# Adaptive-norm column sums by selector matmul, and the reordered start of the first phase (block order, PSUM banks, queue for the small positional loads)

A Trainium2 kernel in Tile, reviewed for correctness before it was run.

## The reference

~~~python
import jax
import jax.numpy as jnp
from jax import lax
import numpy as np
D_MODEL = 1024
BATCH = 1
SEQ = 256
DEPTH = 2
N_MIXERS = 2
EPS = 1e-6
A_HEADS = 16
A_GROUPS = 4
A_HEAD_DIM = 64
A_WIDTH = A_HEADS * A_HEAD_DIM
CMP_LEN = 32
CMP_STRIDE = 16
CMP_HIDDEN = 256
SLC_LEN = 64
SLC_TOP = 16
WIN = 512
Q_BLOCK = 64
A_KV_COLS = 6 * A_GROUPS * A_HEAD_DIM
A_SPLITS = (A_WIDTH, A_WIDTH + A_KV_COLS, A_WIDTH + A_KV_COLS + 3 * A_HEADS)
A_IN_COLS = 2 * A_WIDTH + A_KV_COLS + 3 * A_HEADS
B_HEADS = 8
B_QK_DIM = 128
B_V_DIM = 256
B_WIDTH = B_HEADS * B_V_DIM
B_QK_COLS = 2 * B_HEADS * B_QK_DIM
CONV_WIDTH = 4
CHUNK = 64
B_SPLITS = (B_QK_COLS, B_QK_COLS + B_WIDTH, B_QK_COLS + B_WIDTH + B_HEADS,
            B_QK_COLS + B_WIDTH + 2 * B_HEADS, B_QK_COLS + 2 * B_WIDTH + 2 * B_HEADS)
B_IN_COLS = B_QK_COLS + 3 * B_WIDTH + 2 * B_HEADS
kernel_name = 'nsa_mlstm_hybrid_block'
def rmsnorm(x, g):
    xf = x.astype(jnp.float32)
    xf = xf * lax.rsqrt(jnp.mean(xf * xf, axis=-1, keepdims=True) + EPS)
    return xf.astype(x.dtype) * g
def alibi_slopes(n):
    return jnp.asarray(2.0 ** (-8.0 * np.arange(1, n + 1) / n), jnp.float32)
def masked_probs(s, mask):
    s = jnp.where(mask, s, -jnp.inf)
    m = jnp.max(s, axis=-1, keepdims=True)
    m = jnp.where(jnp.isfinite(m), m, 0.0)
    p = jnp.exp(s - m)
    return p / jnp.maximum(jnp.sum(p, axis=-1, keepdims=True), 1e-30)
def selection_overlap(seq):
    n_cmp = seq // CMP_STRIDE - CMP_LEN // CMP_STRIDE + 1
    n_sel = seq // SLC_LEN
    c0 = np.arange(n_cmp)[:, None] * CMP_STRIDE
    s0 = np.arange(n_sel)[None, :] * SLC_LEN
    ov = np.clip(np.minimum(c0 + CMP_LEN, s0 + SLC_LEN) - np.maximum(c0, s0), 0, None)
    return jnp.asarray(ov / CMP_LEN, jnp.float32)
def compress_tokens(kv, pe, w1, b1, w2, b2):
    B, S, G, DH = kv.shape
    r = CMP_LEN // CMP_STRIDE
    n_chunk = S // CMP_STRIDE
    n_cmp = n_chunk - r + 1
    chunks = kv.reshape(B, n_chunk, CMP_STRIDE, G, DH)
    blocks = jnp.concatenate([chunks[:, i:i + n_cmp] for i in range(r)], axis=2) + pe[:, None, :]
    flat = blocks.transpose(0, 1, 3, 2, 4).reshape(B, n_cmp, G, CMP_LEN * DH)
    return jax.nn.gelu(flat @ w1 + b1) @ w2 + b2
def nsa_mixer(h, w_in, cmp_pe, cmp_w1, cmp_b1, cmp_w2, cmp_b2, w_out):
    B, S, _ = h.shape
    G, HG, DH = A_GROUPS, A_HEADS // A_GROUPS, A_HEAD_DIM
    f32 = jnp.float32
    scale = DH ** -0.5
    slopes = alibi_slopes(A_HEADS).reshape(G, HG)
    q, kv, gate_logits, z = jnp.split(h @ w_in, A_SPLITS, axis=-1)
    q = q.reshape(B, S, G, HG, DH)
    kv = kv.reshape(B, S, 6, G, DH)
    t = jnp.arange(S)
    k_cmp = compress_tokens(kv[:, :, 0], cmp_pe[0], cmp_w1[0], cmp_b1[0], cmp_w2[0], cmp_b2[0])
    v_cmp = compress_tokens(kv[:, :, 1], cmp_pe[1], cmp_w1[1], cmp_b1[1], cmp_w2[1], cmp_b2[1])
    n_cmp = k_cmp.shape[1]
    end_c = jnp.arange(n_cmp) * CMP_STRIDE + (CMP_LEN - 1)
    dist_c = (t[:, None] - end_c[None, :]).astype(f32)
    s_cmp = jnp.einsum('bsghd,bcgd->bghsc', q, k_cmp).astype(f32) * scale - slopes[:, :, None, None] * dist_c
    p_cmp = masked_probs(s_cmp, dist_c >= 0)
    o_cmp = jnp.einsum('bghsc,bcgd->bsghd', p_cmp.astype(v_cmp.dtype), v_cmp)
    n_sel = S // SLC_LEN
    n_top = min(SLC_TOP, n_sel)
    imp = jnp.einsum('bghsc,cj->bgsj', p_cmp, selection_overlap(S))
    blk = jnp.arange(n_sel)[None, :]
    cur = (t // SLC_LEN)[:, None]
    forced = (blk == 0) | (blk == cur) | (blk == cur - 1)
    score = jnp.where(forced, jnp.inf, jnp.where(blk <= cur, imp, -jnp.inf))
    _, sel_idx = lax.top_k(score, n_top)
    k_slc = kv[:, :, 2].reshape(B, n_sel, SLC_LEN, G, DH).transpose(0, 3, 1, 2, 4)
    v_slc = kv[:, :, 3].reshape(B, n_sel, SLC_LEN, G, DH).transpose(0, 3, 1, 2, 4)
    gather = jax.vmap(jax.vmap(lambda blocks, ix: blocks[ix]))
    pad = ((0, 0), (WIN, 0), (0, 0), (0, 0))
    k_win = jnp.pad(kv[:, :, 4], pad)
    v_win = jnp.pad(kv[:, :, 5], pad)
    n_qb = S // Q_BLOCK
    q_blocks = jnp.moveaxis(q.reshape(B, n_qb, Q_BLOCK, G, HG, DH), 1, 0)
    idx_blocks = jnp.moveaxis(sel_idx.reshape(B, G, n_qb, Q_BLOCK, n_top), 2, 0)
    def query_block(args):
        j, qb, ib = args
        q0 = j * Q_BLOCK
        tq = q0 + jnp.arange(Q_BLOCK)
        ks = gather(k_slc, ib)
        vs = gather(v_slc, ib)
        key_pos = ib[..., None] * SLC_LEN + jnp.arange(SLC_LEN)
        dist = (tq[None, None, :, None, None] - key_pos).astype(f32)[:, :, None]
        s = jnp.einsum('bqghd,bgqnkd->bghqnk', qb, ks).astype(f32) * scale - slopes[None, :, :, None, None, None] * dist
        p = masked_probs(s.reshape(B, G, HG, Q_BLOCK, -1), (dist >= 0).reshape(B, G, 1, Q_BLOCK, -1))
        o_s = jnp.einsum('bghqm,bgqmd->bqghd', p.astype(vs.dtype), vs.reshape(B, G, Q_BLOCK, -1, DH))
        kw = lax.dynamic_slice_in_dim(k_win, q0, WIN + Q_BLOCK, axis=1)
        vw = lax.dynamic_slice_in_dim(v_win, q0, WIN + Q_BLOCK, axis=1)
        kpos = q0 - WIN + jnp.arange(WIN + Q_BLOCK)
        dist_w = tq[:, None] - kpos[None, :]
        mask_w = (dist_w >= 0) & (dist_w < WIN) & (kpos[None, :] >= 0)
        s = jnp.einsum('bqghd,bkgd->bghqk', qb, kw).astype(f32) * scale - slopes[None, :, :, None, None] * dist_w.astype(f32)
        p = masked_probs(s, mask_w)
        o_w = jnp.einsum('bghqk,bkgd->bqghd', p.astype(vw.dtype), vw)
        return o_s, o_w
    o_slc, o_win = lax.map(query_block, (jnp.arange(n_qb), q_blocks, idx_blocks))
    o_slc = jnp.moveaxis(o_slc, 0, 1).reshape(B, S, G, HG, DH)
    o_win = jnp.moveaxis(o_win, 0, 1).reshape(B, S, G, HG, DH)
    gates = jax.nn.sigmoid(gate_logits).reshape(B, S, 3, G, HG, 1)
    o = gates[:, :, 0] * o_cmp + gates[:, :, 1] * o_slc + gates[:, :, 2] * o_win
    y = o.reshape(B, S, A_WIDTH) * jax.nn.silu(z)
    return y @ w_out
def causal_conv(x, w, b):
    C = x.shape[-1]
    y = lax.conv_general_dilated(x, w[:, None, :], window_strides=(1,), padding=[(CONV_WIDTH - 1, 0)],
                                 dimension_numbers=('NWC', 'WIO', 'NWC'), feature_group_count=C)
    return y + b
def mlstm_chunkwise(q, k, v, i_pre, log_f):
    B, H, S, DK = q.shape
    DV = v.shape[-1]
    N, L = S // CHUNK, CHUNK
    f32 = jnp.float32
    q = q.reshape(B, H, N, L, DK)
    k = k.reshape(B, H, N, L, DK)
    v = v.reshape(B, H, N, L, DV)
    i_pre = i_pre.reshape(B, H, N, L)
    b = jnp.cumsum(log_f.reshape(B, H, N, L), axis=-1)
    g = b[..., -1]
    a = g[..., None] - b + i_pre
    m_loc = jnp.max(a, axis=-1)
    w = jnp.exp(a - m_loc[..., None])
    c_loc = jnp.einsum('bhnlk,bhnlv->bhnkv', k * w[..., None], v)
    n_loc = jnp.einsum('bhnl,bhnlk->bhnk', w, k)
    def step(carry, xs):
        c_st, n_st, m_st = carry
        c_l, n_l, m_l, g_l = xs
        m_new = jnp.maximum(g_l + m_st, m_l)
        s_old = jnp.exp(g_l + m_st - m_new)
        s_new = jnp.exp(m_l - m_new)
        c_next = s_old[..., None, None] * c_st + s_new[..., None, None] * c_l
        n_next = s_old[..., None] * n_st + s_new[..., None] * n_l
        return (c_next, n_next, m_new), (c_st, n_st, m_st)
    init = (jnp.zeros((B, H, DK, DV), f32), jnp.zeros((B, H, DK), f32), jnp.zeros((B, H), f32))
    xs = (jnp.moveaxis(c_loc, 2, 0), jnp.moveaxis(n_loc, 2, 0), jnp.moveaxis(m_loc, 2, 0), jnp.moveaxis(g, 2, 0))
    _, (c_prev, n_prev, m_prev) = lax.scan(step, init, xs)
    c_prev = jnp.moveaxis(c_prev, 0, 2)
    n_prev = jnp.moveaxis(n_prev, 0, 2)
    m_prev = jnp.moveaxis(m_prev, 0, 2)
    causal = jnp.tril(jnp.ones((L, L), bool))
    log_d = jnp.where(causal, b[..., :, None] - b[..., None, :] + i_pre[..., None, :], -jnp.inf)
    m_inter = b + m_prev[..., None]
    m_j = jnp.maximum(jnp.max(log_d, axis=-1), m_inter)
    s = jnp.einsum('bhnjk,bhnsk->bhnjs', q, k) * jnp.exp(log_d - m_j[..., None])
    w_inter = jnp.exp(m_inter - m_j)
    num = jnp.einsum('bhnjs,bhnsv->bhnjv', s, v) + w_inter[..., None] * jnp.einsum('bhnjk,bhnkv->bhnjv', q, c_prev)
    den = jnp.sum(s, axis=-1) + w_inter * jnp.einsum('bhnjk,bhnk->bhnj', q, n_prev)
    h = num / jnp.maximum(jnp.abs(den), jnp.exp(-m_j))[..., None]
    return h.reshape(B, H, S, DV)
def mlstm_mixer(h, w_in, conv_w, conv_b, gate_b, head_g, w_out):
    B, S, _ = h.shape
    H, DK, DV = B_HEADS, B_QK_DIM, B_V_DIM
    f32 = jnp.float32
    qk, v, gi, gf, og, z = jnp.split(h @ w_in, B_SPLITS, axis=-1)
    qk = jax.nn.silu(causal_conv(qk, conv_w, conv_b))
    q, k = jnp.split(qk, 2, axis=-1)
    q = q.reshape(B, S, H, DK).transpose(0, 2, 1, 3).astype(f32)
    k = k.reshape(B, S, H, DK).transpose(0, 2, 1, 3).astype(f32) * (DK ** -0.5)
    v = v.reshape(B, S, H, DV).transpose(0, 2, 1, 3).astype(f32)
    i_pre = (gi + gate_b[0]).astype(f32).transpose(0, 2, 1)
    log_f = jax.nn.log_sigmoid((gf + gate_b[1]).astype(f32)).transpose(0, 2, 1)
    hh = mlstm_chunkwise(q, k, v, i_pre, log_f)
    hh = hh * lax.rsqrt(jnp.mean(hh * hh, axis=-1, keepdims=True) + EPS)
    hh = hh.transpose(0, 2, 1, 3).reshape(B, S, B_WIDTH).astype(h.dtype) * head_g
    y = jax.nn.sigmoid(og) * hh * jax.nn.silu(z)
    return y @ w_out
def setup_inputs(seed: int = 0) -> dict:
    key = jax.random.key(seed)
    ks = jax.random.split(key, 20)
    D = D_MODEL
    n_a = (DEPTH + 1) // 2
    n_b = DEPTH // 2
    def nrm(k, shape, s):
        return jax.random.normal(k, shape, jnp.float32) * s
    x = nrm(ks[0], (BATCH, SEQ, D), 1.0)
    c = nrm(ks[1], (BATCH, D), 1.0)
    ada_w = nrm(ks[2], (DEPTH, D, 3 * D), 0.3 * D ** -0.5)
    ada_b = nrm(ks[3], (DEPTH, 3 * D), 0.01)
    norm_g = 1.0 + nrm(ks[4], (DEPTH, D), 0.02)
    final_g = 1.0 + nrm(ks[5], (D,), 0.02)
    a_w_in = nrm(ks[6], (n_a, D, A_IN_COLS), D ** -0.5)
    a_cmp_pe = nrm(ks[7], (n_a, 2, CMP_LEN, A_HEAD_DIM), 0.1)
    a_cmp_w1 = nrm(ks[8], (n_a, 2, CMP_LEN * A_HEAD_DIM, CMP_HIDDEN), (CMP_LEN * A_HEAD_DIM) ** -0.5)
    a_cmp_b1 = nrm(ks[9], (n_a, 2, CMP_HIDDEN), 0.01)
    a_cmp_w2 = nrm(ks[10], (n_a, 2, CMP_HIDDEN, A_HEAD_DIM), CMP_HIDDEN ** -0.5)
    a_cmp_b2 = nrm(ks[11], (n_a, 2, A_HEAD_DIM), 0.01)
    a_w_out = nrm(ks[12], (n_a, A_WIDTH, D), A_WIDTH ** -0.5)
    b_w_in = nrm(ks[13], (n_b, D, B_IN_COLS), D ** -0.5)
    b_conv_w = nrm(ks[14], (n_b, CONV_WIDTH, B_QK_COLS), CONV_WIDTH ** -0.5)
    b_conv_b = nrm(ks[15], (n_b, B_QK_COLS), 0.01)
    b_i_bias = nrm(ks[16], (n_b, B_HEADS), 0.1)
    b_f_bias = jnp.linspace(3.0, 6.0, B_HEADS, dtype=jnp.float32)[None, :] + nrm(ks[17], (n_b, B_HEADS), 0.1)
    b_gate_b = jnp.stack([b_i_bias, b_f_bias], axis=1)
    b_head_g = 1.0 + nrm(ks[18], (n_b, B_WIDTH), 0.02)
    b_w_out = nrm(ks[19], (n_b, B_WIDTH, D), B_WIDTH ** -0.5)
    return {'x': x, 'c': c, 'ada_w': ada_w, 'ada_b': ada_b, 'norm_g': norm_g, 'final_g': final_g,
            'a_w_in': a_w_in, 'a_cmp_pe': a_cmp_pe, 'a_cmp_w1': a_cmp_w1, 'a_cmp_b1': a_cmp_b1,
            'a_cmp_w2': a_cmp_w2, 'a_cmp_b2': a_cmp_b2, 'a_w_out': a_w_out,
            'b_w_in': b_w_in, 'b_conv_w': b_conv_w, 'b_conv_b': b_conv_b, 'b_gate_b': b_gate_b,
            'b_head_g': b_head_g, 'b_w_out': b_w_out}
def reference(x, c, ada_w, ada_b, norm_g, final_g,
              a_w_in, a_cmp_pe, a_cmp_w1, a_cmp_b1, a_cmp_w2, a_cmp_b2, a_w_out,
              b_w_in, b_conv_w, b_conv_b, b_gate_b, b_head_g, b_w_out):
    for i in range(DEPTH):
        shift, scale, gate = jnp.split(c @ ada_w[i] + ada_b[i], 3, axis=-1)
        h = rmsnorm(x, norm_g[i]) * (1.0 + scale[:, None, :]) + shift[:, None, :]
        li = i // N_MIXERS
        if i % N_MIXERS == 0:
            y = nsa_mixer(h, a_w_in[li], a_cmp_pe[li], a_cmp_w1[li], a_cmp_b1[li],
                          a_cmp_w2[li], a_cmp_b2[li], a_w_out[li])
        else:
            y = mlstm_mixer(h, b_w_in[li], b_conv_w[li], b_conv_b[li], b_gate_b[li],
                            b_head_g[li], b_w_out[li])
        x = x + gate[:, None, :] * y
    return rmsnorm(x, final_g)
_drawn_inputs = setup_inputs
def setup_inputs(seed=0):
    import zlib
    import numpy as np
    out = dict(_drawn_inputs(seed))
    spreads = {}
    factors = {'ada_b': 8.0,
     'norm_g': 8.0,
     'final_g': 7.202,
     'a_cmp_pe': 7.765,
     'a_cmp_b1': 21.575,
     'a_cmp_b2': 42.338,
     'b_conv_b': 200.0,
     'b_head_g': 136.634}
    for name, (base, spread) in spreads.items():
        noise = np.random.default_rng([zlib.crc32(name.encode()), seed]).standard_normal(out[name].shape)
        drawn = base * np.exp(spread * noise) if base else spread * noise
        out[name] = jnp.asarray(drawn.astype(out[name].dtype))
    for name, factor in factors.items():
        out[name] = (out[name] * factor).astype(out[name].dtype)
    return out
~~~

## The kernel before

This version passed the check below.

Parts that the change does not touch are left out, as marked.

~~~python
import numpy as np
import concourse.bacc as bacc
import concourse.bass as bass
import concourse.tile as tile
from concourse import mybir
from concourse.bass_utils import run_bass_kernel_spmd
F32 = mybir.dt.float32
F32R = mybir.dt.float32r
BF16 = mybir.dt.bfloat16
I32 = mybir.dt.int32
AF = mybir.ActivationFunctionType
OP = mybir.AluOpType
AX = mybir.AxisListType
P = 128
SEQ = 256
D = 1024
KC = D // P
SLOPES = [float(np.float32(2.0 ** (-8.0 * h / 16))) for h in range(1, 17)]
BIG = 1e32
class Kernel:
    def __init__(self, nc, tc, t):
        self.nc, self.tc, self.t = nc, tc, t
# ... lines 23 to 26 left out
    def bank(self, i):
        return self.pp.tile([P, 512], F32, name=self.nm("bank"), tag=f"b{i}", bufs=1)
    def T(self, pool, shape, dt=F32, tag=None, bufs=1):
        tag = tag or self.nm("one")
        return pool.tile(shape, dt, name=self.nm(tag), tag=tag, bufs=bufs)
    RAW = 10
    SMALL = 20
    WBUF = 6
    def stream_init(self):
        self.queue, self.loaded, self.pos, self.rpos = [], 0, 0, 0
        self.homes, self.guests, self.guests_in = {}, {}, False
        self.raws, self.parts, self.used, self.live = {}, {}, set(), []
        self.explicit, self.spare = False, {}
        self.mpos, self.pending, self.weighted = 0, [], ()
# ... lines 41 to 45 left out
    def _room(self, n):
        if n in self.homes:
            tag, part, bufs = self.homes[n]
            before = [m for m in self.homes if m < n and self.homes[m][0] == tag]
            if bufs == 1:
                return self.guests_in and (part or self.used.issuperset(before))
        else:
            before, bufs = [m for m in range(n) if m not in self.homes], self.RAW
        return self.used.issuperset(before[: max(0, len(before) - bufs + 1)])
    def _load_one(self):
# ... lines 56 to 62 left out
        else:
            raw = self.pw.tile([P, 1024], F32, name=self.nm("raw"), tag="raw", bufs=self.RAW)
# ... lines 65 to 69 left out
        for dst, src in pieces:
            self.nc.sync.dma_start(dst(v), src)
        if self.small and self.loaded >= self.SMALL:
            self.nc.sync.dma_start(*self.small.pop(0))
        self.raws[self.loaded] = v
        self.loaded += 1
    def take_raw(self, count):
        self._load()
        out = []
        for _ in range(count):
# ... lines 80 to 83 left out
            while n >= self.loaded:
                self._load_one()
            out.append(self.raws.pop(n))
            self.used.add(n)
        return out
# ... lines 89 to 119 left out
    def part_tiles(self, m):
# ... lines 121 to 123 left out
        return [self.pw.tile([P, 1152], F32R, name=self.nm(tag), tag=tag, bufs=self.WBUF)[:, c0 : c0 + 1024] for tag in ("wh", "wl")]
    def make_hi(self, m):
        while m >= self.loaded:
            self._load_one()
        raw = self.raws.pop(m)
        if m in self.weighted:
            self.nc.vector.tensor_tensor(raw[:, 512:], raw[:, 512:], self.gate1[:, 512:], op=OP.mult)
# ... lines 131 to 143 left out
        for v, src in views:
            self.nc.scalar.activation(v(hi), src, AF.Copy)
        return m, hi, lo, views
    def make_lo(self, m, hi, lo, views):
# ... lines 148 to 163 left out
    def rsqrt(self, pool, v, n):
        nc = self.nc
        y = self.T(pool, [P, 8], tag="rs_y", bufs=2)[:, :n]
        a = self.T(pool, [P, 8], tag="rs_a", bufs=2)[:, :n]
        nc.vector.tensor_tensor(y.bitcast(I32), v.bitcast(I32), self.int1[:, :n], op=OP.logical_shift_right)
        nc.vector.tensor_tensor(y.bitcast(I32), y.bitcast(I32), self.intm[:, :n], op=OP.bitwise_xor)
        nc.vector.tensor_scalar(y, y, 1.8352579509690352e-20, None, op0=OP.mult)
        for _ in range(3):
            nc.vector.scalar_tensor_tensor(a, y, -0.5, v, op0=OP.mult, op1=OP.mult)
            nc.vector.tensor_tensor(a, a, y, op=OP.mult)
            nc.vector.scalar_tensor_tensor(y, a, 1.5, y, op0=OP.add, op1=OP.mult)
        return y
    def rms_rsqrt(self, ss, n, bias=None):
        nc, pc = self.nc, self.pc
        bias = self.eps if bias is None else bias
        S = lambda tag: self.T(pc, [P, 2], tag=tag, bufs=2)[:, :n]
        s, v, y, a = S("rq_s"), S("rq_v"), S("rq_y"), S("rq_a")
        nc.scalar.activation(s, ss, AF.Sqrt, scale=1.0 / D, bias=bias)
        nc.vector.tensor_scalar(v, ss, 1.0 / D, bias, op0=OP.mult, op1=OP.add)
        nc.vector.reciprocal(y, s)
        nc.vector.tensor_tensor(a, y, y, op=OP.mult)
        nc.vector.scalar_tensor_tensor(a, a, -0.5, v, op0=OP.mult, op1=OP.mult)
        nc.vector.scalar_tensor_tensor(y, a, 1.5, y, op0=OP.add, op1=OP.mult)
        return y
    def ada_rows(self, bank, raws, n=512, blocks=None):
        nc = self.nc
        w = int(raws[0].shape[2])
        per = int(raws[0].shape[1])
        for b in blocks or range(n // w):
            for k in range(2):
                for j in range(4):
                    kc = j + 4 * k
                    nc.tensor.matmul(
                        bank[32 * j : 32 * j + 32, b * w : b * w + w], self.crep[:, kc], raws[(b * KC + kc) // per][:, kc % per],
                        start=(k == 0), stop=(k == 1), tile_position=(0, 32 * j),
                    )
    def build(self):
        nc, tc = self.nc, self.tc
        with (
            tc.tile_pool(name="pc", bufs=1) as self.pc,
            tc.tile_pool(name="pw", bufs=1) as self.pw,
            tc.tile_pool(name="pp", bufs=1, space=bass.MemoryType.PSUM) as self.pp,
        ):
            with tc.tile_pool(name="p1", bufs=1) as self.p1:
                self.setup()
                self.layer1()
            with tc.tile_pool(name="p2", bufs=1) as self.p2:
                self.layer2()
    def warm(self, n, i=7):
        b = self.bank(i)
        for _ in range(n):
            self.nc.tensor.matmul(b, self.still[:, 0:P], self.still, start=True, stop=True)
    def setup(self):
        nc, t, pc = self.nc, self.t, self.pc
        self.x = self.T(pc, [P, 2, D])
        self.hbuf = self.T(pc, [P, 2 * KC * SEQ + 80], F32R)
        self.h_views(0)
        xr = t["x"][0].rearrange("(a p) d -> p a d", p=P)
        row = lambda ap: ap.rearrange("(a p) -> a p", p=P)
        prc = self.T(self.p1, [32, P])
        nc.sync.dma_start(prc[0:8], row(t["c"][0]))
        nc.scalar.dma_start(prc[8:16], row(t["norm_g"][0]))
        nc.scalar.dma_start(prc[16:32], row(t["ada_b"][0, 0:2048]))
        for a in range(2):
            nc.sync.dma_start(self.x[:, a], xr[:, a])
        prab = self.T(self.p1, [P, 256], tag="prab")
        prm, pre = prab[:120, 0:P], prab[:33, P:256]
        nc.sync.dma_start(pre[0:32], t["a_cmp_pe"][0].rearrange("j (u r) d -> (j u) (r d)", r=2))
        nc.sync.dma_start(pre[32:33].rearrange("o (j d) -> o j d", j=2), t["a_cmp_b2"][0, 0:1].unsqueeze(1).to_broadcast([1, 2, 64]))
        g = nc.gpsimd
        still = self.still = self.T(self.p1, [P, 512], BF16, tag="y32", bufs=2)
        nc.vector.memset(still, 0.0)
        self.warm(9)
        self.eps = self.T(pc, [P, 1])
        g.memset(self.eps, 1e-6)
        self.ident = self.T(pc, [P, P])
        g.memset(self.ident, 0.0)
        g.affine_select(self.ident, self.ident, pattern=[[-1, P]], compare_op=OP.not_equal, fill=1.0, base=0, channel_multiplier=1)
        self.sel = self.T(pc, [P, P])
        g.memset(self.sel, 0.0)
        for j in range(4):
            g.memset(self.sel[32 * j : 32 * j + 1], 1.0)
        early = self.T(self.p1, [P, 1024], tag="early")
        self.b1bc = early[:, 0:256]
        self.b2v = self.T(self.p1, [P, 64])
        self.w2k = early[:, 256:512].rearrange("p (a j d) -> p a j d", a=2, j=2)
        self.w2v = self.T(self.p1, [P, 2, 64])
        self.bif = self.T(pc, [8, 2])
        for j in range(2):
            g.dma_start(self.bif[:, j : j + 1], t["b_gate_b"][0, j].rearrange("(h o) -> h o", o=1))
        self.int1 = self.T(pc, [P, 8], I32)
        self.intm = self.T(pc, [P, 8], I32)
        g.memset(self.int1, 1)
        g.memset(self.intm, 0x7FFFFFFF)
        self.dm = self.T(self.p1, [P, 4, SEQ])
        for j in range(4):
            g.iota(self.dm[:, j], pattern=[[-1, SEQ]], base=P, channel_multiplier=1, allow_small_or_imprecise_dtypes=True)
            if j:
                g.tensor_scalar(self.dm[:, j], self.dm[:, j], 4.0 ** -j, None, op0=OP.mult)
            g.affine_select(self.dm[:, j], self.dm[:, j], pattern=[[-1, SEQ]], compare_op=OP.is_ge, fill=BIG, base=P, channel_multiplier=1)
        self.dc = early[:, 512:1024].rearrange("p (a i g s) -> p a i g s", a=2, i=4, g=4)
        for a in range(2):
            g.iota(self.dc[:, a].rearrange("p i g s -> p (i g) s"), pattern=[[0, 16], [-16, 16]], base=P * a - 31, channel_multiplier=1, allow_small_or_imprecise_dtypes=True)
            for i in range(4):
                for gg in range(4):
                    g.tensor_scalar(self.dc[:, a, i, gg], self.dc[:, a, i, gg], SLOPES[gg * 4 + i], None, op0=OP.mult)
            g.affine_select(self.dc[:, a].rearrange("p i g s -> p (i g) s"), self.dc[:, a].rearrange("p i g s -> p (i g) s"), pattern=[[0, 16], [-16, 16]], compare_op=OP.is_ge, fill=BIG, base=P * a - 31, channel_multiplier=1)
        m32 = self.T(self.p1, [P, P], tag="m32")
        g.memset(m32, 0.0)
        g.affine_select(m32, m32, pattern=[[1, P]], compare_op=OP.is_ge, fill=-1e30, base=0, channel_multiplier=-1)
        self.mask = self.T(pc, [P, P], BF16)
        self.identb = self.T(pc, [P, P], BF16)
        self.selh = self.T(pc, [P, 8], F32R)
        g.tensor_copy(self.mask, m32)
        g.tensor_copy(self.identb, self.ident)
        nc.vector.tensor_copy(self.selh, self.ident[:, 32:40])
        nc.vector.tensor_copy(self.selh[0:8], self.ident[0:8, 0:8])
        self.slc = self.T(self.p1, [P, 4])
        for i in range(4):
            g.memset(self.slc[:, i : i + 1], SLOPES[i])
        self.prc, self.prm, self.pre = prc, prm, pre
    def small_loads(self):
        nc, t = self.nc, self.t
# ... lines 287 to 293 left out
        for j in range(2):
            self.small.append((self.b1bc[64 * j : 64 * j + 64], t["a_cmp_b1"][0, j].partition_broadcast(64)))
        self.small.append((self.b2v, t["a_cmp_b2"][0, 1].partition_broadcast(P)))
        for n, w in enumerate((self.w2k[:, 1], self.w2v)):
            self.small.append((w, t["a_cmp_w2"][0, n].rearrange("(p a) d -> p a d", a=2)))
# ... lines 299 to 301 left out
    def layer1(self):
        nc, t, pc, p1 = self.nc, self.t, self.pc, self.p1
        ident = self.ident
        self.stream_init()
        win = t["a_w_in"][0]
# ... lines 307 to 323 left out
        winr = win.rearrange("(k p) m -> p k m", p=P)
        def cols_block(k0, kn, c0, n):
            self.add("s", [P, kn, n], (lambda v: v, winr[:, k0 : k0 + kn, c0 : c0 + n]))
        def hidden(u):
            for j in range(2):
# ... lines 329 to 345 left out
    def first_phase(self, place):
        nc, pc, p1, ident = self.nc, self.pc, self.p1, self.ident
        self.explicit = True
        bt = self.bank(6)
        nc.tensor.transpose(bt[:, 0:32], self.prc, ident[:32, :32])
        self.warm(6)
        pca = self.pca = self.T(pc, [P, 96])
        nc.vector.tensor_copy(pca[:, 0:32], bt[:, 0:32])
        self.crep = self.T(pc, [P, KC, 32])
        nc.vector.tensor_copy(self.crep, pca[:, 0:8].unsqueeze(2).to_broadcast([P, 8, 32]))
        nc.vector.tensor_scalar(pca[:, 24:32], pca[:, 24:32], 1.0, None, op0=OP.add)
        xT = self.T(p1, [P, KC, SEQ], tag="xT")
        ss = self.T(p1, [P, 56], tag="ss2")[:, 0:2]
# ... lines 359 to 370 left out
        r = self.rms_rsqrt(ss, 2)
        for cs in (slice(0, P), slice(P, D)):
            nc.vector.tensor_scalar(xn[1][:, cs], self.x[:, 1, cs], r[:, 1:2], None, op0=OP.mult)
            nc.scalar.activation(xn[0][:, cs], self.x[:, 0, cs], AF.Copy, scale=r[:, 0:1])
        def rows():
            bank = self.bank(7)
            self.ada_rows(bank, self.take_raw(4))
            A = self.T(pc, [P, 512], tag="adaA", bufs=2)
            nc.vector.tensor_copy(A, bank)
            return A
        def columns(kk, A):
            cols = self.ada_sums(A, 8, 16, 24, kk, 7, "cols", 2)
            return [(cols[:, n : n + 1], cols[:, 2 + n : 3 + n]) for n in range(2)]
        def modulate(kk, cols):
            sh, sc = cols
            nc.vector.tensor_scalar(self.hh[:, kk], xT[:, kk], sc, sh, op0=OP.mult, op1=OP.add)
            h32 = self.T(p1, [P, SEQ], tag="y32", bufs=2)
            nc.scalar.activation(h32, xT[:, kk], AF.Identity, bias=sh, scale=sc)
            return h32
        def rest(kk, h32):
            nc.vector.tensor_sub(self.hl[:, kk], h32, self.hh[:, kk].bitcast(F32))
        def transposed(kc, n, b):
            b = b.rearrange("p (k m) -> p k m", k=n)
            for k in range(n):
                for a in range(2):
                    nc.tensor.transpose(b[:, k, a * P : a * P + P], xn[a][:, (kc + k) * P : (kc + k) * P + P], ident)
            return xT[:, kc : kc + n], b
        def proj(kk):
            for n, c0 in ((8, 0), (6, 4)) if kk < KC - 1 else ((6, 4), (8, 0)):
                wh, wl = self.take()
                order = [*range(0, n, 2), *range(1, n, 2)] if kk == 0 and n == 8 else range(n)
                for m in range(3):
                    for ch in order:
                        out = acc[c0 + ch // 2][:, (ch % 2) * 256 : (ch % 2) * 256 + 256]
                        w, h = ((wh, self.hh), (wl, self.hh), (wh, self.hl))[m]
                        nc.tensor.matmul(out, w[:, ch * P : ch * P + P], h[:, kk], start=(kk == 0 and m == 0 and ch % 2 == 0), stop=(kk == 7 and m == 2), skip_group_check=True)
                        yield
        bank, raws = self.bank(7), self.take_raw(4)
        A = self.T(pc, [P, 512], tag="adaA", bufs=2)
        sums = self.T(pc, [P, 4], tag="cols", bufs=4)
        def turned(cb, k0, k1):
            for k in range(k0, k1):
                nc.tensor.transpose(cb[:, k * P : k * P + P], A[:, k * P : k * P + P], ident)
        def summed(cb, k0, k1):
            cs = slice(k0 * P, k1 * P)
            rows = cb[:, cs].rearrange("p (k j r) -> p k j r", j=4, r=32)[:, :, :, 0]
            nc.vector.tensor_reduce(sums[:, k0:k1], rows, axis=AX.X, op=OP.add)
            if k0 == 0:
                nc.vector.tensor_tensor(sums[:, 0:2], sums[:, 0:2], pca[:, 16:18], op=OP.add)
            else:
                n = k0 - 2
                nc.vector.scalar_tensor_tensor(sums[:, k0:k1], sums[:, k0:k1], pca[:, 24 + n : 25 + n], pca[:, 8 + n : 9 + n], op0=OP.add, op1=OP.mult)
        self.ada_rows(bank, raws, 512, (0,))
        nc.tensor.transpose(bt[:, 32:65], self.pre, ident[:33, :33])
        copies = [transposed(2 * k, 2, self.bank(k)) for k in range(4)]
        self.guests_in = True
        nc.vector.tensor_copy(pca[:, 32:65], bt[:, 32:65])
        nc.vector.tensor_copy(A[:, 0:256], bank[:, 0:256])
        for k in range(2):
            nc.vector.tensor_copy(*copies[k])
            nc.scalar.activation(*copies[2 + k], AF.Copy)
        cb = self.bank(6)
        turned(cb, 0, 2)
        summed(cb, 0, 2)
        self.warm(2, 5)
        self.ada_rows(bank, raws, 512, (1,))
        m, hi, lo, views = self.make_hi(place[0][0])
        nc.vector.tensor_copy(A[:, 256:384], bank[:, 256:384])
        turned(cb, 2, 3)
        summed(cb, 2, 3)
        h32 = modulate(0, (sums[:, 0:1], sums[:, 2:3]))
        self.make_lo(m, hi, lo, views)
        rest(0, h32)
        nc.vector.tensor_copy(A[:, 384:512], bank[:, 384:512])
        self.make(place[0][1])
        cols = [(sums[:, 1:2], sums[:, 3:4])]
        acc = self.acc = [self.bank(i) for i in range(7)]
        when = {1: (28, 33), 3: (20, 26), 5: (14, 20), **{kk: (None, 22) for kk in (0, 2, 4, 6)}}
        for kk in range(KC):
            for n, _ in enumerate(proj(kk)):
                if (kk, n) == (0, 20):
                    b7 = self.bank(7)
                    turned(b7, 3, 4)
                    summed(b7, 3, 4)
                if kk < KC - 1:
                    start, end = when[kk]
                    if n == start:
                        A = rows()
                    elif n == (10 if kk else 18):
                        parts = self.make_hi(place[kk + 1][0])
                    elif n == end:
                        if start:
                            cols = columns(kk + 1, A)
                        h32 = modulate(kk + 1, cols.pop(0))
                        self.make_lo(*parts)
                        rest(kk + 1, h32)
                        self.make(place[kk + 1][1])
                elif not n:
                    self.mpos = max(place[kk]) + 1
                    self.split_next()
                elif n == 17:
                    self.evac_cmp(acc[4:6])
    def evac_cmp(self, accs):
        nc, p1 = self.nc, self.p1
        self.E, self.F = [], {}
        for n, acc in enumerate(accs):
            E = self.T(p1, [P, 4, 17, 8], tag="tz", bufs=2)
            self.E.append(E)
            nc.vector.memset(E[:, :, 16], 0.0)
            src = acc.rearrange("p (c x r) -> p c r x", c=2, r=2)
            for half in range(2):
                for par in range(2):
                    dst = E[64 * par : 64 * par + 64, half::2, 0:16].rearrange("p c s u -> p c (s u)")
                    nc.scalar.activation(dst, src[64 * half : 64 * half + 64, :, par], AF.Copy)
            self.embed(n, 0, nc.vector)
        for n in range(2):
# ... lines 487 to 490 left out
    def embed(self, n, o, eng):
        F = self.F[n, o] = self.T(self.p1, [P, 8, 4, 16], tag="PT", bufs=4)
        pe = self.pca[:, 32 + 16 * n + 8 * o : 40 + 16 * n + 8 * o]
        eng.tensor_tensor(F.rearrange("p u g s -> p g s u"), self.E[n][:, :, o : 16 + o], pe.unsqueeze(1).unsqueeze(1).to_broadcast([P, 4, 16, 8]), op=OP.add)
    def dup_split(self, K, br, acc):
        nc = self.nc
        KH, KL = K
        src = [acc[64 * half : 64 * half + 64].rearrange("p (c k) -> p c k", c=2) for half in range(2)]
        sl = lambda t, h, half: t[64 * h : 64 * h + 64, half::2, br * SEQ : br * SEQ + SEQ]
        for half in range(2):
            nc.scalar.activation(sl(KH, half, half), src[half], AF.Copy)
        for half in range(2):
            nc.vector.tensor_sub(sl(KL, half, half), src[half], sl(KH, half, half).bitcast(F32))
        def again(K, half):
            return sl(K, 1 - half, half), sl(K, half, half).bitcast(F32)
        def high():
            for half in range(2):
                nc.scalar.activation(*again(KH, half), AF.Copy)
        def low():
            for half in range(2):
                nc.vector.tensor_copy(*again(KL, half))
        return high, low
    def gemm_tok(self, out, wh, wl, kk, a, first, last):
        nc = self.nc
        sl = slice(a * P, a * P + P)
        nc.tensor.matmul(out, self.hh[:, kk, sl], wh, start=first, stop=False, skip_group_check=True)
        nc.tensor.matmul(out, self.hh[:, kk, sl], wl, start=False, stop=False, skip_group_check=True)
        nc.tensor.matmul(out, self.hl[:, kk, sl], wh, start=False, stop=last, skip_group_check=True)
    def nsa(self, acc):
        nc, t, p1, pc, ident = self.nc, self.t, self.p1, self.pc, self.ident
        KH = self.KH = self.T(p1, [P, 4, 512], F32R, tag="KH")
        KL = self.KL = self.T(p1, [P, 4, 512], F32R, tag="KL")
        V = self.V = [self.T(p1, [P, 2, SEQ]) for _ in range(2)]
        G = self.G = self.T(p1, [P, 2, 48])
        self.gate0, self.cols1 = self.T(pc, [P, D], tag="gate"), []
        Q = self.Q = []
        self.st, self.PT, self.f, self.zb = {}, {}, {}, {}
        def queries(i):
# ... lines 529 to 536 left out
            for lo, src, hi in parts:
                nc.scalar.activation(hi, src, AF.Copy, scale=sc)
            for lo, src, hi in parts:
                nc.vector.scalar_tensor_tensor(lo, src, sc, hi.bitcast(F32), op0=OP.mult, op1=OP.subtract)
# ... lines 541 to 547 left out
        def ws_block(b, k):
            wh, wl = self.take()
            for ch in range(2):
                for k4 in range(4):
                    sl = slice(k4 * 256 + ch * P, k4 * 256 + ch * P + P)
                    self.gemm_ws(b[:, ch * 256 : ch * 256 + 256], wh[:, sl], wl[:, sl], 4 * k + k4, first=(k == 0 and k4 == 0 and ch == 0), last=(k == 1 and k4 == 3))
        def vg_block(n):
            wh, wl = self.take()
            for a in range(2):
                for k in range(3 if n < 2 else 2):
                    sl = slice(k * 304, k * 304 + 304)
                    self.gemm_tok(bg[a][:, 0:304], wh[:, sl], wl[:, sl], 3 * n + k, a, first=(n + k == 0), last=(3 * n + k == 7))
        def vs_block(b, k):
            wh, wl = self.take()
            for a in range(2):
                for k4 in range(4):
                    sl = slice(k4 * 256, k4 * 256 + 256)
                    self.gemm_tok(b[:, a * 256 : a * 256 + 256], wh[:, sl], wl[:, sl], 4 * k + k4, a, first=(k == 0 and k4 == 0 and a == 0), last=(k == 1 and k4 == 3))
        high0, low0 = self.dup_split((KH, KL), 0, acc[6])
        self.split_next()
        self.split_next()
        b7 = self.bank(7)
        ws_block(b7, 0)
        queries(0)
        hidden(0)
        self.split_next()
        queries(1)
        ws_block(b7, 1)
        high0()
        high1, low1 = self.dup_split((KH, KL), 1, b7)
        self.split_next()
        low0()
# ... lines 580 to 592 left out
        for a in range(2):
            nc.scalar.activation(V[1][:, a], bg[a][:, 0:256], AF.Copy)
            nc.scalar.activation(G[:, a], bg[a][:, 256:304], AF.Tanh, scale=0.5)
        nc.vector.tensor_scalar(G, G, 1.0, 0.25, op0=OP.add, op1=OP.mult)
        b7 = self.bank(7)
        vs_block(b7, 0)
        self.hi_next()
        self.lo_next()
# ... lines 601 to 611 left out
        self.hi_next()
        vs_block(b7, 1)
        nc.scalar.activation(V[0].rearrange("p a k -> p (a k)"), b7, AF.Copy)
        nc.vector.scalar_tensor_tensor(h1, h2, 1.0, h1, op0=OP.add, op1=OP.mult)
        self.lo_next()
# ... lines 617 to 622 left out
        for k in range(2):
            nc.tensor.transpose(b[:, k * P : k * P + P], h1.rearrange("p (m k) -> p k m", k=2)[:, k], ident)
        hk = self.T(p1, [P, 2, 64])
        hv = self.T(p1, [P, 2, 2, 64])
        bv = b[:, 0:256].rearrange("p (k j m) -> p k j m", k=2, j=2)
        nc.vector.tensor_copy(hk, bv[:, :, 0])
        nc.vector.tensor_copy(hv, bv[:, :, 1].unsqueeze(2).to_broadcast([P, 2, 2, 64]))
        self.T_pair(0, 1)
        self.go(z, 12)
# ... lines 632 to 635 left out
        for k in range(2):
            nc.tensor.matmul(kb[:, 64:128], hv[:, k].rearrange("p d m -> p (d m)"), self.w2v[:, k], start=(k == 0), stop=(k == 1), skip_group_check=True)
        nc.tensor.transpose(kb[:, 128:248], self.prm, ident[:120, :120])
        kc = self.T(p1, [P, 4, 32])
        nc.gpsimd.memset(kc, 0.0)
        nc.vector.tensor_scalar(kc[:, :, 0:16], kb[:, 0:64].rearrange("p (g s) -> p g s", g=4), 0.5, self.pca[:, 64:65], op0=OP.mult, op1=OP.add)
        v32 = self.T(p1, [P, P], tag="m32")[:, 0:64]
        nc.vector.scalar_tensor_tensor(v32, kb[:, 64:128], 0.5, self.b2v, op0=OP.mult, op1=OP.add)
        Vc = self.Vc = [self.T(p1, [P, 256], F32R, tag=tag).rearrange("p (g d) -> p g d", g=4) for tag in ("prab", "Vl")]
        vm = self.T(p1, [P, SEQ], tag="y32", bufs=2).rearrange("p (g d) -> p g d", g=4)
        nc.vector.tensor_tensor(vm, v32.unsqueeze(1).to_broadcast([P, 4, 64]), self.gmask.unsqueeze(2).to_broadcast([P, 4, 64]), op=OP.mult)
        nc.scalar.activation(Vc[0], vm, AF.Copy)
        nc.vector.tensor_sub(Vc[1], vm, Vc[0].bitcast(F32))
        self.go(z, 4)
        self.z_tanh(0)
        self.z_out(0)
        pcb = self.pcb = self.T(pc, [P, 96])
        nc.scalar.activation(pcb[:, 0:80], kb[:, 152:232], AF.Copy)
        nc.scalar.activation(pcb[:, 80:96], kb[:, 232:248], AF.Copy, scale=0.5)
        nc.vector.tensor_copy(self.pca[:, 65:89], kb[:, 128:152])
        nc.vector.tensor_scalar(self.pca[:, 81:89], self.pca[:, 81:89], 1.0, None, op0=OP.add)
        St = [self.T(p1, [P, 2, SEQ], tag="y32", bufs=2) for _ in range(2)]
        def cmp_scores(i2):
# ... lines 659 to 850 left out
    def gate_steps(self, n, bi, b2=None):
# ... lines 852 to 856 left out
        A = self.T(self.pc, [P, 512], tag="adaA", bufs=2)
# ... lines 858 to 865 left out
    def cols_steps(self, s, bi):
# ... lines 867 to 871 left out
        A = self.T(self.pc, [P, 512], tag="adaA", bufs=2)
# ... lines 873 to 876 left out
    def S(self, n):
        nc, p1 = self.nc, self.p1
        i, gp = n // 2, n % 2
        Q, KH, KL = self.Q[i], self.KH, self.KL
# ... lines 881 to 965 left out
    def stream_rest(self):
# ... lines 967 to 1008 left out
        self.weighted = range(len(self.queue) - 4, len(self.queue))
    def wo_stream(self, wo, k0, k1):
        for k in range(k0, k1):
            self.add("t", [P, 1024], (lambda v: v, wo[k * P : k * P + P]))
# ... lines 1013 to 1036 left out
    def gate_rows(self, l, n, out, bi):
# ... lines 1038 to 1043 left out
        A = self.T(self.pc, [P, 512], tag="adaA", bufs=2)
# ... lines 1045 to 1048 left out
        nc.vector.tensor_copy(out[:, 512 * n : 512 * n + 512], bank)
    def out_proj(self, pieces, ends, N, parts, rows, pin=False):
        nc = self.nc
        def mm(k, wh, wl, a, c0, c1, out, pin=False):
# ... lines 1053 to 1093 left out
    def turn(self):
# ... lines 1095 to 1107 left out
        held = {}
        def last(a, half, ks):
            for k in ks:
                self.out_mm(k, *held[k], a, *pieces[a][half])
# ... lines 1112 to 1145 left out
        def rest(a, k4):
            ks, sl = slice(4 * k4, 4 * k4 + 4), slice(a * P, a * P + P)
            nc.vector.tensor_sub(self.hl[:, ks, sl], h32[a, k4][1], self.hh[:, ks, sl].bitcast(F32))
        def products(out, blocks, a, n, ms=range(3)):
            per = 1024 // n
            for m in ms:
# ... lines 1152 to 1181 left out
        A = self.T(pc, [P, 512], tag="adaA", bufs=2)
# ... lines 1183 to 1219 left out
        GT = self.T(pc, [P, 2, 16])
# ... lines 1221 to 1253 left out
    def layer2(self):
# ... lines 1255 to 1258 left out
        V = self.T(p2, [P, 2, 8, 258], F32R, tag="V")
        VL = [self.T(p2, [P, 2, 258], F32R, tag=f"num{h}") for h in range(8)]
        NUM = {}
# ... lines 1262 to 1290 left out
        GF = self.T(p2, [P, 2, 2, 8])
# ... lines 1292 to 1319 left out
        DT = self.T(p2, [P, 8, 384], tag="DT")
# ... lines 1321 to 1333 left out
        for a in range(2):
            nc.tensor.transpose(b[:, 8 * a : 8 * a + 8], M[:, a * P : a * P + P], ident[:8, :8])
        nc.vector.tensor_copy(GF[:, 1].rearrange("p a h -> p (a h)"), b[:, 0:16])
        QK = self.T(p2, [P, 16, SEQ], tag="QK")
# ... lines 1338 to 1351 left out
        def head(h):
# ... lines 1353 to 1359 left out
            pl = self.T(p2, [P, 384], F32R, tag="pl", bufs=2)
            nc.scalar.activation(ph, pt, AF.Copy)
            nc.vector.tensor_sub(pl, pt, ph.bitcast(F32))
            n0, n1 = self.bank(4 + 2 * (h % 2)), self.bank(5 + 2 * (h % 2))
# ... lines 1364 to 1374 left out
        def factor(b4):
            hs = slice(4 * b4, 4 * b4 + 4)
            S = lambda tag: self.T(p2, [P, 2, 4], tag=tag, bufs=2)
            dn, v = S("dn"), S("fv")
# ... lines 1379 to 1414 left out
        def y_unit(h, y):
            b = self.bank(6)
            for c in range(2):
                for a in range(2):
                    nc.tensor.transpose(b[:, c * SEQ + a * P : c * SEQ + a * P + P], y[:, a, 256 * (h % 2) + c * P : 256 * (h % 2) + c * P + P], ident)
            for c in range(2):
                nc.scalar.activation(yh[:, 2 * h + c], b[:, c * SEQ : c * SEQ + SEQ], AF.Copy, scale=pcb[:, 80 + 2 * h + c : 81 + 2 * h + c])
            for c in range(2):
                k = 2 * h + c
# ... lines 1424 to 1440 left out
        pieces = [[(512 * half, 512 * half + 512, self.bank(2 * a + half)) for half in range(2)] for a in range(2)]
        rows = lambda k: (yh[:, k], yl[:, k])
        def wide_bs():
            return [self.bank(4 + a) for a in range(2)]
        def project(parts, ends=None):
            for a, c0, c1, out in self.out_proj(pieces, ends, 16, parts, rows, True):
                if c0 == 0:
                    v, part = self.eps, None
                cs, n = slice(c0, c1), c1 - c0
                xs = self.x[:, a, cs]
                self.residual(p2, None if c0 else self.gate1, a, c0, c1, out)
                if part:
# ... lines 1453 to 1458 left out
                else:
                    nc.scalar.activation(out, xs, AF.Square, accum_out=ss[:, 0:1])
                    if not a or not c0:
                        nc.vector.tensor_tensor(xo[:, a, cs], xs, finalg[:, cs], op=OP.mult)
                if c1 < D:
                    part = ss[:, 0:1], ss[:, 1:2]
# ... lines 1465 to 1469 left out
                if a:
                    quarter = lambda v, q: v.rearrange("p (h q d) -> p h q d", h=2, q=2)[:, :, q]
                    for q, dma in ((0, nc.sync), (1, nc.scalar)):
                        v = slice(256 * q, 256 * q + 256)
                        w = slice(512 + 256 * q, 768 + 256 * q)
                        nc.scalar.activation(xo[:, a, v], xo[:, a, v], AF.Copy, scale=r)
                        nc.vector.scalar_tensor_tensor(xo[:, a, w], self.x[:, a, w], r, finalg[:, w], op0=OP.mult, op1=OP.mult)
                        dma.dma_start(quarter(o, q), quarter(xo[:, a], q))
                else:
                    for os in (slice(0, 512), slice(512, D)):
                        nc.scalar.activation(xo[:, a, os], xo[:, a, os], AF.Copy, scale=r)
                        nc.sync.dma_start(o[:, os], xo[:, a, os])
        self.gate1 = self.T(pc, [P, D], tag="gate")
        ones = self.T(p2, [P, P], F32R)
# ... lines 1484 to 1512 left out
        project(range(8, 12))
        for a in range(2):
            self.residual(p2, self.gate1, a, *pieces[a][1])
        ends = [pieces[0][0], (512, 1024, self.bank(4))], [pieces[1][0], (512, 768, self.bank(5)[:, 0:256]), (768, 1024, self.bank(7)[:, 0:256])]
        with self.tc.manual_schedule(engines={mybir.EngineType.DVE, mybir.EngineType.Activation}):
            project(range(12, 16), ends)
    def gemm_ws(self, out, wh, wl, kk, first, last, skip=True):
        nc = self.nc
        nc.tensor.matmul(out, wh, self.hh[:, kk], start=first, stop=False, skip_group_check=skip)
        nc.tensor.matmul(out, wh, self.hl[:, kk], start=False, stop=False, skip_group_check=skip)
        nc.tensor.matmul(out, wl, self.hh[:, kk], start=False, stop=last, skip_group_check=skip)
    def ada_cols(self, raws, g0, b0, s0, s, bi, tag, w):
        nc, pca = self.nc, self.pca
        n = 2 * w * P
        bank = self.bank(bi)
        self.ada_rows(bank, raws, n)
        A = self.T(self.pc, [P, 512], tag="adaA", bufs=2)
        nc.vector.tensor_copy(A[:, :n], bank[:, :n])
        return self.ada_sums(A, g0, b0, s0, s, bi, tag, w)
    def ada_sums(self, A, g0, b0, s0, s, bi, tag, w, full=False):
        nc, pca = self.nc, self.pca
        n = 2 * w * P
        bank = self.bank(bi)
        for k in range(2 * w):
            nc.tensor.transpose(bank[:, k * P : k * P + P], A[:, k * P : k * P + P], self.ident)
        cols = self.T(self.pc, [P, 4], tag=tag, bufs=4)[:, : 2 * w]
        rows = bank[:, :n].rearrange("p (k j) -> p k j", j=P) if full else bank[:, :n].rearrange("p (k j r) -> p k j r", j=4, r=32)[:, :, :, 0]
        nc.vector.tensor_reduce(cols, rows, axis=AX.X, op=OP.add)
        both = cols.rearrange("p (b k) -> p b k", b=2)
        nc.vector.tensor_tensor(both, both, pca[:, b0 : b0 + 16].rearrange("p (b k) -> p b k", b=2)[:, :, s : s + w], op=OP.add)
        nc.vector.tensor_tensor(cols[:, w : 2 * w], cols[:, w : 2 * w], pca[:, g0 + s : g0 + s + w], op=OP.mult)
        return cols
def build(nc, tc, arrays):
    t = {}
    for name, a in arrays.items():
        t[name] = nc.dram_tensor("in_" + name, a.shape, F32, kind="ExternalInput").ap()
    t["out"] = nc.dram_tensor("out", (1, SEQ, D), F32, kind="ExternalOutput").ap()
    Kernel(nc, tc, t).build()
def kernel(**inputs):
    arrays = {k: np.ascontiguousarray(v) for k, v in inputs.items()}
    nc = bacc.Bacc("TRN2", target_bir_lowering=False, num_devices=1, dynamic_dma_scratch_size=4096)
    with tile.TileContext(nc, schedule_with_timeline_sim=True) as tc:
        build(nc, tc, arrays)
    r = run_bass_kernel_spmd(nc, [{"in_" + k: v for k, v in arrays.items()}], core_ids=[0])
    return r.results[0]["out"]
~~~

## The change

The change shortens the start of layer 1. The four partial rows of each shift/scale column are now summed by one fp32 matmul against a column of `self.sel`, instead of a 128×128 transpose followed by a strided `tensor_reduce` on VectorE. The second block of adaptive weights is split by halves so that its first matmuls run as soon as their raw tile arrives, and the transposes of `xn` are spread between them. The loads of the positional encoding and key bias move to the GpSimd queue, and their transpose moves into the first projection loop, which leaves the sync queue free for `x` and weights.

~~~diff
--- before.py
+++ after.py
@@ -184,14 +184,14 @@
         nc.vector.tensor_tensor(a, y, y, op=OP.mult)
         nc.vector.scalar_tensor_tensor(a, a, -0.5, v, op0=OP.mult, op1=OP.mult)
         nc.vector.scalar_tensor_tensor(y, a, 1.5, y, op0=OP.add, op1=OP.mult)
         return y
-    def ada_rows(self, bank, raws, n=512, blocks=None):
+    def ada_rows(self, bank, raws, n=512, blocks=None, ks=range(2)):
         nc = self.nc
         w = int(raws[0].shape[2])
         per = int(raws[0].shape[1])
         for b in blocks or range(n // w):
-            for k in range(2):
+            for k in ks:
                 for j in range(4):
                     kc = j + 4 * k
                     nc.tensor.matmul(
                         bank[32 * j : 32 * j + 32, b * w : b * w + w], self.crep[:, kc], raws[(b * KC + kc) // per][:, kc % per],
@@ -227,10 +227,8 @@
         for a in range(2):
             nc.sync.dma_start(self.x[:, a], xr[:, a])
         prab = self.T(self.p1, [P, 256], tag="prab")
         prm, pre = prab[:120, 0:P], prab[:33, P:256]
-        nc.sync.dma_start(pre[0:32], t["a_cmp_pe"][0].rearrange("j (u r) d -> (j u) (r d)", r=2))
-        nc.sync.dma_start(pre[32:33].rearrange("o (j d) -> o j d", j=2), t["a_cmp_b2"][0, 0:1].unsqueeze(1).to_broadcast([1, 2, 64]))
         g = nc.gpsimd
         still = self.still = self.T(self.p1, [P, 512], BF16, tag="y32", bufs=2)
         nc.vector.memset(still, 0.0)
         self.warm(9)
@@ -250,8 +248,10 @@
         self.w2v = self.T(self.p1, [P, 2, 64])
         self.bif = self.T(pc, [8, 2])
         for j in range(2):
             g.dma_start(self.bif[:, j : j + 1], t["b_gate_b"][0, j].rearrange("(h o) -> h o", o=1))
+        g.dma_start(pre[0:32], t["a_cmp_pe"][0].rearrange("j (u r) d -> (j u) (r d)", r=2))
+        g.dma_start(pre[32:33].rearrange("o (j d) -> o j d", j=2), t["a_cmp_b2"][0, 0:1].unsqueeze(1).to_broadcast([1, 2, 64]))
         self.int1 = self.T(pc, [P, 8], I32)
         self.intm = self.T(pc, [P, 8], I32)
         g.memset(self.int1, 1)
         g.memset(self.intm, 0x7FFFFFFF)
@@ -409,37 +409,35 @@
         A = self.T(pc, [P, 512], tag="adaA", bufs=2)
         sums = self.T(pc, [P, 4], tag="cols", bufs=4)
         def turned(cb, k0, k1):
             for k in range(k0, k1):
-                nc.tensor.transpose(cb[:, k * P : k * P + P], A[:, k * P : k * P + P], ident)
+                nc.tensor.matmul(cb[:, 64 + k : 65 + k], A[:, k * P : k * P + P], self.sel[:, 0:1], start=True, stop=True, skip_group_check=True)
         def summed(cb, k0, k1):
-            cs = slice(k0 * P, k1 * P)
-            rows = cb[:, cs].rearrange("p (k j r) -> p k j r", j=4, r=32)[:, :, :, 0]
-            nc.vector.tensor_reduce(sums[:, k0:k1], rows, axis=AX.X, op=OP.add)
             if k0 == 0:
-                nc.vector.tensor_tensor(sums[:, 0:2], sums[:, 0:2], pca[:, 16:18], op=OP.add)
+                nc.vector.tensor_tensor(sums[:, 0:2], cb[:, 64:66], pca[:, 16:18], op=OP.add)
             else:
                 n = k0 - 2
-                nc.vector.scalar_tensor_tensor(sums[:, k0:k1], sums[:, k0:k1], pca[:, 24 + n : 25 + n], pca[:, 8 + n : 9 + n], op0=OP.add, op1=OP.mult)
+                nc.vector.scalar_tensor_tensor(sums[:, k0:k1], cb[:, 64 + k0 : 64 + k1], pca[:, 24 + n : 25 + n], pca[:, 8 + n : 9 + n], op0=OP.add, op1=OP.mult)
         self.ada_rows(bank, raws, 512, (0,))
-        nc.tensor.transpose(bt[:, 32:65], self.pre, ident[:33, :33])
-        copies = [transposed(2 * k, 2, self.bank(k)) for k in range(4)]
-        self.guests_in = True
-        nc.vector.tensor_copy(pca[:, 32:65], bt[:, 32:65])
+        copies = [transposed(2 * k, 2, self.bank(k)) for k in range(2)]
         nc.vector.tensor_copy(A[:, 0:256], bank[:, 0:256])
         for k in range(2):
             nc.vector.tensor_copy(*copies[k])
-            nc.scalar.activation(*copies[2 + k], AF.Copy)
+        self.ada_rows(bank, raws, 512, (1,), (0,))
         cb = self.bank(6)
         turned(cb, 0, 2)
         summed(cb, 0, 2)
-        self.warm(2, 5)
-        self.ada_rows(bank, raws, 512, (1,))
+        copies = [transposed(4, 2, self.bank(4))]
+        nc.scalar.activation(*copies[0], AF.Copy)
+        self.ada_rows(bank, raws, 512, (1,), (1,))
+        copies = [transposed(6, 2, self.bank(5))]
+        self.guests_in = True
         m, hi, lo, views = self.make_hi(place[0][0])
         nc.vector.tensor_copy(A[:, 256:384], bank[:, 256:384])
         turned(cb, 2, 3)
         summed(cb, 2, 3)
         h32 = modulate(0, (sums[:, 0:1], sums[:, 2:3]))
+        nc.scalar.activation(*copies[0], AF.Copy)
         self.make_lo(m, hi, lo, views)
         rest(0, h32)
         nc.vector.tensor_copy(A[:, 384:512], bank[:, 384:512])
         self.make(place[0][1])
@@ -450,9 +448,11 @@
             for n, _ in enumerate(proj(kk)):
                 if (kk, n) == (0, 20):
                     b7 = self.bank(7)
                     turned(b7, 3, 4)
+                    nc.tensor.transpose(b7[:, 0:33], self.pre, ident[:33, :33])
                     summed(b7, 3, 4)
+                    nc.scalar.activation(pca[:, 32:65], b7[:, 0:33], AF.Copy)
                 if kk < KC - 1:
                     start, end = when[kk]
                     if n == start:
                         A = rows()
@@ -1533,14 +1533,12 @@
         nc, pca = self.nc, self.pca
         n = 2 * w * P
         bank = self.bank(bi)
         for k in range(2 * w):
-            nc.tensor.transpose(bank[:, k * P : k * P + P], A[:, k * P : k * P + P], self.ident)
+            nc.tensor.matmul(bank[:, k : k + 1], A[:, k * P : k * P + P], self.sel[:, 0:1], start=True, stop=True, skip_group_check=True)
         cols = self.T(self.pc, [P, 4], tag=tag, bufs=4)[:, : 2 * w]
-        rows = bank[:, :n].rearrange("p (k j) -> p k j", j=P) if full else bank[:, :n].rearrange("p (k j r) -> p k j r", j=4, r=32)[:, :, :, 0]
-        nc.vector.tensor_reduce(cols, rows, axis=AX.X, op=OP.add)
-        both = cols.rearrange("p (b k) -> p b k", b=2)
-        nc.vector.tensor_tensor(both, both, pca[:, b0 : b0 + 16].rearrange("p (b k) -> p b k", b=2)[:, :, s : s + w], op=OP.add)
+        both = [v.rearrange("p (b k) -> p b k", b=2) for v in (cols, bank[:, : 2 * w])]
+        nc.vector.tensor_tensor(both[0], both[1], pca[:, b0 : b0 + 16].rearrange("p (b k) -> p b k", b=2)[:, :, s : s + w], op=OP.add)
         nc.vector.tensor_tensor(cols[:, w : 2 * w], cols[:, w : 2 * w], pca[:, g0 + s : g0 + s + w], op=OP.mult)
         return cols
 def build(nc, tc, arrays):
     t = {}
~~~

## The check

The check is the build for the chip, then a run in the instruction-level simulator with its race detector on. The run must end, and the outputs must be finite and agree with the reference within bounds. The ways it can end:

A. it passes
B. a data race: two accesses to the same memory (SBUF, PSUM or DRAM) that nothing orders, a PSUM bank conflict among them
C. a semaphore race: a wait that different increments can meet, or an increment or clear that is not ordered with a wait and can change what the wait sees
D. deadlock or hang: instructions wait on each other for ever, whether the build finds the cycle, the simulator stops, or the run times out
E. NaN or inf turns up in an output or on the way
F. wrong values: finite, but they differ from the reference by more than the check allows
G. a read of memory that was never written or still holds another tile's data, or an access out of bounds
H. the build refuses the kernel: no space, an operand or instruction that the hardware rules do not allow, or a check of the builder such as low-precision accumulation
I. the chip stops the program with an error

## The review, before the run

**Selector matmul.** `self.sel` is zero except for ones in partitions 0, 32, 64 and 96. `matmul(out[:, k], A[:, k*P:...], self.sel[:, 0:1])` gives out[m] = A[0,m] + A[32,m] + A[64,m] + A[96,m]. The old view `"p (k j r) -> p k j r", r=32)[:, :, :, 0]` summed exactly those rows. Both operands are fp32, the output is [128,1], and A has all 128 rows written because `ada_rows` fills four groups of 32. The zeros therefore multiply finite data.

**Several starts in one bank.** Each one-column matmul has `start=True`. By the Trainium skill's PSUM page this clears written-bits over the bank, not data. Each column is written once and never accumulated into, so columns 64 to 66 of `cb` and 0 to 3 in `ada_sums` survive.

**Operands of `summed`.** Columns 64:66 plus `pca[:, 16:18]` give the shifts. Column 66 with `pca[:, 24:25]`, `pca[:, 8:9]`, and column 67 with 25 and 9, give the scales. Each VectorE op has one PSUM input. `sums[:, 3:4]` is written at (0, 20) and used at n == 22. `A` is rebound by `rows()` first at kk = 1.

**Split of `ada_rows`.** With w = 256 and per = 4, block 1 half 0 reads raws[2] and half 1 reads raws[3]. `start=(k == 0)` and `stop=(k == 1)` still bracket each quadrant's group. Only banks 6 and 4 are written between the halves, so nothing clears bank 7's bits. The copy of `bank[:, 0:256]` is traced before half 0, and Tile orders the same-bank pair.

**Banks.**
- b6 goes `bt`, `cb`, `acc[6]`. `bt`'s shown last reader is now the copy of columns 0:32.
- b4 and b5 hold the transposes of xn blocks 4–5 and 6–7, each drained by a ScalarE copy traced before `acc` is made.
- b0 and b1 are drained by VectorE. All eight xT blocks are still written.
- `b7` holds the transpose in 0:33 and the sum in column 67. They are disjoint, and the ScalarE and VectorE reads of the bank are ordered by Tile.

No wait points forward in program order, so no slot cycle appears.

**`guests_in`.** It is now set after the last `transposed` call, hence after the last traced read of `xn`. No load call lies between the old and new positions except behind it: `make_hi` comes after, `take_raw(4)` before.

**Positional loads.** The source and destination patterns are unchanged. There are about 34 short runs, with no cast, and GpSimd DMAs were already in use for `bif`. `pca[:, 32:65]` is written at kk = 0. Its shown readers are `embed`, from `evac_cmp` at kk = 7, and `kc` later.

**`ada_sums`.** The first `tensor_tensor` writes all of `cols` from `bank[:, : 2 * w]`. The shapes are [P, 2, w] on all sides, and nothing unwritten is read.

**Least trust.** `ada_sums` keeps `full=False` in its signature, but the body no longer looks at it. A caller with `full=True` wanted the sum of all 128 rows and would now get only four, giving finite wrong scale and shift values. The shown caller, `columns`, does not pass it, nor does `ada_cols`. Some callers are in left-out lines, notably `cols_steps` and perhaps `turn`. `cols_steps` has the same outline as `gate_steps`, with an `adaA` tile after a few lines, which fits the replicated rows of `ada_rows`. `s0` in the same signature is already dead, so a second dead argument is plausible.

Second in doubt is the builder's acceptance of a one-column fp32 moving operand. No rule in the Trainium skill's TensorE page forbids it.

Numerics: the sum of the same four fp32 values changes only in its rounding. All selection blocks are taken (n_sel = 4, top 16), so no discrete choice can flip.

A 0.82, B 0.02, C 0.01, D 0.03, E 0.01, F 0.06, G 0.02, H 0.03, I 0.00.

Forecast: A.

## The result

The version passed the check. It also gave the right result on a Trainium2 chip.

## An earlier try

An earlier version of this change produced NaN or inf:

~~~text
NonfiniteError: bank_98_378 has 4224 nan elements, 100%
~~~

From that version to this one:

~~~diff
--- before.py
+++ after.py
@@ -243,18 +243,20 @@
             g.memset(self.sel[32 * j : 32 * j + 1], 1.0)
         early = self.T(self.p1, [P, 1024], tag="early")
         self.b1bc = early[:, 0:256]
         self.b2v = self.T(self.p1, [P, 64])
         self.w2k = early[:, 256:512].rearrange("p (a j d) -> p a j d", a=2, j=2)
         self.w2v = self.T(self.p1, [P, 2, 64])
         self.bif = self.T(pc, [8, 2])
         for j in range(2):
             g.dma_start(self.bif[:, j : j + 1], t["b_gate_b"][0, j].rearrange("(h o) -> h o", o=1))
+        g.dma_start(pre[0:32], t["a_cmp_pe"][0].rearrange("j (u r) d -> (j u) (r d)", r=2))
+        g.dma_start(pre[32:33].rearrange("o (j d) -> o j d", j=2), t["a_cmp_b2"][0, 0:1].unsqueeze(1).to_broadcast([1, 2, 64]))
         self.int1 = self.T(pc, [P, 8], I32)
         self.intm = self.T(pc, [P, 8], I32)
         g.memset(self.int1, 1)
         g.memset(self.intm, 0x7FFFFFFF)
         self.dm = self.T(self.p1, [P, 4, SEQ])
         for j in range(4):
             g.iota(self.dm[:, j], pattern=[[-1, SEQ]], base=P, channel_multiplier=1, allow_small_or_imprecise_dtypes=True)
             if j:
                 g.tensor_scalar(self.dm[:, j], self.dm[:, j], 4.0 ** -j, None, op0=OP.mult)
~~~

## Which parts matter

Each of these was run through the same check:

- the change without its part at lines 193 to 232 (from `for k in range(2):`) of the kernel before: passed the check
- the change without its part at lines 254 to 427 (from `self.int1 = self.T(pc, [P, 8], I32)`) of the kernel before: produced NaN or inf ("NonfiniteError: bank_38_190 has 4224 nan elements, 100%")
- the change without its part at lines 454 to 1542 (from `summed(b7, 3, 4)`) of the kernel before: read memory that it had not written, or went out of bounds ("RuntimeError: Attempt to read data for sbuf tensor one_40_41_201 (id: 26) accessed memory that's uninitialized")

## Why

**The positional loads.** `pre` has two shown writers, `g.dma_start(pre[0:32], ...)` and `g.dma_start(pre[32:33]...)`, and one shown reader, `nc.tensor.transpose(b7[:, 0:33], self.pre, ident[:33, :33])`. Tile orders the reader behind both loads. It cannot invent a load that is missing.

The earlier try shows this. It differed from the final version only in lacking the two GpSimd loads. It ended with `bank_98_378 has 4224 nan elements, 100%`, and 4224 is 128 × 33, the exact size of that transpose's output. The run without the part from line 254 agrees: the sync loads were gone, the new ones were absent, and the transpose into `bt[:, 32:65]` was back. It reported the same 4224 NaN elements, in a different bank tile.

**The copy into `pca[:, 32:65]`.** This copy moved to `nc.scalar.activation(pca[:, 32:65], b7[:, 0:33], AF.Copy)` in the first trip, kk = 0. Its first shown reader is `embed`, reached from `evac_cmp` when kk is 7. With the part from line 454 left out, neither the old copy nor the new one exists, and the simulator stopped on uninitialized memory in `one_40_41_201`. That name is of the untagged kind, and `pca` is untagged. The message does not name `pca`, so that step is a reading of the code.

**The selector matmul.** `self.sel` holds ones at partitions 0, 32, 64 and 96. The new matmul therefore adds the same four rows that the strided `tensor_reduce` picked. `A` is written on all 128 rows by the four 32-row groups of `ada_rows`, so the zeros of `sel` multiply finite numbers. By the arithmetic alone, a row of NaN would turn a whole column into NaN, since NaN times zero is NaN (not run).

**Several starts in one bank.** Columns 64 to 66 of `cb`, and column 67 beside 0:33 of `b7`, are written by separate matmuls, the one-column ones with `start=True`. The Trainium skill's page "PSUM — Partial Sum Buffer" says that such a start clears written-bits over the bank, on the 32-partition quadrants it writes, and leaves data alone. No column is accumulated into afterwards. A sum built from two matmuls, with another start in the same bank and quadrant between them, would have lost its first half (not run). The four groups of `ada_rows` do interleave their starts in one bank, but each has its own quadrant.

**The split of `ada_rows`.** Between the halves of block 1 the PE writes banks 6 and 4 only, so the open groups in bank 7 keep their bits. The run without the part from line 193 keeps the full `range(2)` loop. Each of the two calls then does both halves, and the second starts afresh. It passed, so the correct values do not depend on the split. In that run the sync loads of `pre` stayed beside the GpSimd ones, and loading the same bytes twice did no harm.

**Banks reused for `acc`.** Banks 0, 1, 4, 5 and 6 are each read out before `self.acc` is written, in code order. The late copy of xT blocks 6 and 7, `nc.scalar.activation(*copies[0], AF.Copy)`, stands before `acc` is made. Without that copy, xT blocks 6 and 7 would never be written (not run).

**Not settled.** `ada_sums` ignores `full`. The pass shows that the outputs stayed within the bounds. It does not show whether any left-out line passes `full=True`. How `guests_in` shares space with `xn` depends on left-out lines, and no run moved that line alone.

## On a chip

The result states that this version also gave the right values on a Trainium2 chip, so the simulator's pass was borne out there. A pass with correct values says nothing of whether the start became faster. No timing is shown, and the skill's SBUF page warns that descriptor generation for GpSimd DMAs can be starved while VectorE runs in a 2-port mode.

## The review in hindsight

The review was right. The deciding steps were the sum out[m] = A[0,m] + A[32,m] + A[64,m] + A[96,m], matched against the old strided view, and the note that `start=True` clears bits and not data.

One step is right but says less than it could: "**Positional loads.** The source and destination patterns are unchanged." That compares the two forms of the loads, and the paragraph goes on to where `pca[:, 32:65]` is written and read. It does not say that these two lines are the only shown writers of `pre`, with the transpose and that copy hanging on them. The earlier try and two of the runs with a part left out failed along this chain, the run without the part from line 454 by the reading above.

The place named as least trusted, the ignored `full` argument, was a fair suspicion that the shown lines could not close. The one-column fp32 moving operand, its second doubt, was accepted by the build.

## What to carry to other kernels

When a change moves a load or a copy to another queue or a later phase, list every writer and reader of each slice and check that the new writer exists and comes first in code order. A framework that orders accesses cannot supply a write that was dropped in the move. A NaN count can be a strong pointer: 4224 = 128 × 33 is the size of the output of the transpose of `pre`. When a selector matmul replaces a strided reduction, check that every row of the other operand is written with finite values, including those that meet a zero.
